# Start-up of the kernel: completion semaphores for the first adaLN weight loads and the column sums that consume them

A Trainium2 kernel in raw Bass, reviewed for correctness before it was run.

## The reference

~~~python
import math
import jax, jax.numpy as jnp
from jax import lax
import numpy as np
D_MODEL = 1024
BATCH = 1
SEQ = 512
DEPTH = 1
N_MOD = 6
GLA_HEADS = 4
GLA_DK = D_MODEL // 2
GLA_DV = D_MODEL
GLA_HEAD_K = GLA_DK // GLA_HEADS
GLA_HEAD_V = GLA_DV // GLA_HEADS
GLA_LOWRANK = 16
GLA_TAU = 16.0
GLA_CHUNK = 64
DIL_PATTERNS = ((128, 1), (512, 4), (2048, 16))
DIL_GROUPS = len(DIL_PATTERNS)
DIL_HEADS_PER_GROUP = 8
DIL_HEAD_DIM = 64
DIL_HEADS = DIL_GROUPS * DIL_HEADS_PER_GROUP
DIL_WIDTH = DIL_HEADS * DIL_HEAD_DIM
DIL_OUT = DIL_HEADS_PER_GROUP * DIL_HEAD_DIM
DIL_BLOCK = 128
REL_BUCKETS = 32
REL_MAX_DIST = 2048
IN_SPLITS = (GLA_DK, GLA_DK, GLA_DV, GLA_DV, GLA_LOWRANK, DIL_WIDTH, DIL_WIDTH, DIL_WIDTH, D_MODEL, D_MODEL)
IN_COLS = sum(IN_SPLITS)
MOE_GROUPS = 4
MOE_EXPERTS = 8
MOE_TOPK = 2
MOE_FF = D_MODEL // 2
LN_EPS = 1e-5
kernel_name = "hybrid_gla_dilated_attn_hmoe_deepnorm"
def layer_norm(x, g, b):
    xf = x.astype(jnp.float32)
    mu = jnp.mean(xf, -1, keepdims=True)
    var = jnp.mean(jnp.square(xf - mu), -1, keepdims=True)
    return ((xf - mu) * lax.rsqrt(var + LN_EPS) * g + b).astype(x.dtype)
def t5_bucket(dist):
    exact = REL_BUCKETS // 2
    d = jnp.maximum(dist, 1).astype(jnp.float32)
    large = exact + (jnp.log(d / exact) / math.log(REL_MAX_DIST / exact) * (REL_BUCKETS - exact)).astype(jnp.int32)
    large = jnp.minimum(large, REL_BUCKETS - 1)
    return jnp.where(dist < exact, dist, large)
def gla(q, k, v, r, lr, w_gate, b_gate, norm_g):
    B, S, _ = q.shape
    n = S // GLA_CHUNK
    log_a = jax.nn.log_sigmoid((lr @ w_gate + b_gate).astype(jnp.float32)) / GLA_TAU
    def chunks(t, hd):
        return t.reshape(B, n, GLA_CHUNK, GLA_HEADS, hd).transpose(1, 0, 3, 2, 4)
    qc = chunks(q * GLA_HEAD_K ** -0.5, GLA_HEAD_K)
    kc = chunks(k, GLA_HEAD_K)
    vc = chunks(v, GLA_HEAD_V)
    gc = chunks(log_a, GLA_HEAD_K)
    causal = jnp.tril(jnp.ones((GLA_CHUNK, GLA_CHUNK), bool))
    def step(state, inp):
        qi, ki, vi, gi = inp
        b = jnp.cumsum(gi, axis=-2)
        o_inter = jnp.einsum('bhck,bhkv->bhcv', qi * jnp.exp(b), state)
        diff = jnp.where(causal[:, :, None], b[:, :, :, None, :] - b[:, :, None, :, :], -jnp.inf)
        att = jnp.einsum('bhtk,bhtsk,bhsk->bhts', qi, jnp.exp(diff), ki)
        o_intra = jnp.einsum('bhts,bhsv->bhtv', att, vi)
        b_last = b[:, :, -1:, :]
        state = state * jnp.exp(b_last)[:, :, 0, :, None] + jnp.einsum('bhsk,bhsv->bhkv', ki * jnp.exp(b_last - b), vi)
        return state, o_inter + o_intra
    state0 = jnp.zeros((B, GLA_HEADS, GLA_HEAD_K, GLA_HEAD_V), jnp.float32)
    _, o = lax.scan(step, state0, (qc, kc, vc, gc))
    o = o.transpose(1, 0, 3, 2, 4).reshape(B, S, GLA_HEADS, GLA_HEAD_V)
    o = o * lax.rsqrt(jnp.mean(o * o, -1, keepdims=True) + LN_EPS) * norm_g.reshape(GLA_HEADS, GLA_HEAD_V)
    o = o * jax.nn.silu(r.astype(jnp.float32)).reshape(B, S, GLA_HEADS, GLA_HEAD_V)
    return o.reshape(B, S, GLA_DV).astype(q.dtype)
def dilated_group(q, k, v, bias_table, window, dilation):
    B, S, H, Dh = q.shape
    L = S // dilation
    nb = -(-L // DIL_BLOCK)
    Lp = nb * DIL_BLOCK
    def to_blocks(t):
        t = t.reshape(B, L, dilation, H, Dh).transpose(0, 2, 3, 1, 4)
        t = jnp.pad(t, ((0, 0), (0, 0), (0, 0), (0, Lp - L), (0, 0)))
        return t.reshape(B, dilation, H, nb, DIL_BLOCK, Dh)
    def with_prev(t):
        prev = jnp.pad(t, ((0, 0), (0, 0), (0, 0), (1, 0), (0, 0), (0, 0)))[:, :, :, :-1]
        return jnp.concatenate([prev, t], axis=-2)
    qb = to_blocks(q)
    kk = with_prev(to_blocks(k))
    vv = with_prev(to_blocks(v))
    s = jnp.einsum('brhnqe,brhnke->brhnqk', qb, kk).astype(jnp.float32) * Dh ** -0.5
    qi = jnp.arange(DIL_BLOCK)[:, None]
    kj = jnp.arange(2 * DIL_BLOCK)[None, :]
    m = qi + DIL_BLOCK - kj
    n_steps = window // dilation
    band = (m >= 0) & (m <= n_steps)
    key_pos = jnp.arange(nb)[:, None, None] * DIL_BLOCK - DIL_BLOCK + kj[None]
    valid = band[None] & (key_pos >= 0)
    bucket = t5_bucket(jnp.clip(m, 0, n_steps) * dilation)
    bias = jnp.transpose(bias_table[bucket], (2, 0, 1)).astype(jnp.float32)
    s = jnp.where(valid, s + bias[:, None], -jnp.inf)
    mx = jnp.max(s, axis=-1, keepdims=True)
    p = jnp.exp(s - mx)
    den = jnp.sum(p, axis=-1, keepdims=True)
    o = jnp.einsum('brhnqk,brhnke->brhnqe', p / den, vv)
    lse = (mx + jnp.log(den))[..., 0]
    o = o.reshape(B, dilation, H, Lp, Dh)[:, :, :, :L].transpose(0, 3, 1, 2, 4).reshape(B, S, H, Dh)
    lse = lse.reshape(B, dilation, H, Lp)[..., :L].transpose(0, 3, 1, 2).reshape(B, S, H)
    return o, lse
def dilated_attention(q, k, v, rel_bias):
    B, S = q.shape[:2]
    outs, lses = [], []
    for g, (window, dilation) in enumerate(DIL_PATTERNS):
        table = rel_bias[:, g * DIL_HEADS_PER_GROUP:(g + 1) * DIL_HEADS_PER_GROUP]
        o, lse = dilated_group(q[:, :, g], k[:, :, g], v[:, :, g], table, window, dilation)
        outs.append(o)
        lses.append(lse)
    wts = jax.nn.softmax(jnp.stack(lses), axis=0)
    out = jnp.einsum('gbsh,gbshe->bshe', wts, jnp.stack(outs))
    return out.reshape(B, S, DIL_OUT).astype(q.dtype)
def mixer_sublayer(u, w_in, w_gla_gate, b_gla_gate, gla_norm, w_proj_gla, w_proj_attn, w_out, rel_bias):
    B, S, _ = u.shape
    z = u @ w_in
    cuts = np.cumsum(IN_SPLITS)[:-1].tolist()
    qa, ka, va, ra, lra, qd, kd, vd, ga, gd = jnp.split(z, cuts, axis=-1)
    y_gla = gla(qa, ka, va, ra, lra, w_gla_gate, b_gla_gate, gla_norm)
    hs = (B, S, DIL_GROUPS, DIL_HEADS_PER_GROUP, DIL_HEAD_DIM)
    y_att = dilated_attention(qd.reshape(hs), kd.reshape(hs), vd.reshape(hs), rel_bias)
    merged = jax.nn.sigmoid(ga) * (y_gla @ w_proj_gla) + jax.nn.sigmoid(gd) * (y_att @ w_proj_attn)
    return merged @ w_out
def hier_moe(u, w_rg, b_rg, w_re, b_re, w_gate, w_up, w_down):
    B, S, D = u.shape
    xf = u.reshape(-1, D)
    N = xf.shape[0]
    g_logits = (xf @ w_rg + b_rg).astype(jnp.float32)
    g_prob = jax.nn.softmax(g_logits, -1)
    g_val, g_idx = lax.top_k(g_prob, 1)
    e_logits = (xf @ w_re + b_re).astype(jnp.float32).reshape(N, MOE_GROUPS, MOE_EXPERTS)
    e_in = jnp.take_along_axis(e_logits, g_idx[:, :, None], axis=1)[:, 0]
    top_v, top_i = lax.top_k(e_in, MOE_TOPK)
    top_w = jax.nn.softmax(top_v, -1)
    e_w = jnp.sum(jax.nn.one_hot(top_i, MOE_EXPERTS, dtype=jnp.float32) * top_w[..., None], axis=1)
    combine = jax.nn.one_hot(g_idx[:, 0], MOE_GROUPS, dtype=jnp.float32)[:, :, None] * (g_val * e_w)[:, None, :]
    out = jnp.zeros((N, D), jnp.float32)
    for g in range(MOE_GROUPS):
        h = jax.nn.silu(jnp.einsum('nd,edf->nef', xf, w_gate[g])) * jnp.einsum('nd,edf->nef', xf, w_up[g])
        out = out + jnp.einsum('nef,ne,efd->nd', h, combine[:, g], w_down[g])
    return out.reshape(B, S, D).astype(u.dtype)
def setup_inputs(seed: int = 0) -> dict:
    key = jax.random.key(seed)
    ks = jax.random.split(key, 24)
    beta = (8.0 * DEPTH) ** -0.25
    f32 = jnp.float32
    def nrm(k, shape, scale):
        return jax.random.normal(k, shape, f32) * scale
    starts = np.concatenate([[0], np.cumsum(IN_SPLITS)])
    col_scale = np.ones(IN_COLS, np.float32)
    col_scale[starts[2]:starts[3]] = beta
    col_scale[starts[7]:starts[8]] = beta
    Ld = DEPTH
    return {
        "x": nrm(ks[0], (BATCH, SEQ, D_MODEL), 1.0),
        "c": nrm(ks[1], (BATCH, D_MODEL), 1.0),
        "rel_bias": nrm(ks[2], (REL_BUCKETS, DIL_HEADS), 0.1),
        "w_ada": nrm(ks[3], (Ld, D_MODEL, N_MOD * D_MODEL), D_MODEL ** -0.5),
        "b_ada": nrm(ks[4], (Ld, N_MOD * D_MODEL), 0.02),
        "w_in": nrm(ks[5], (Ld, D_MODEL, IN_COLS), D_MODEL ** -0.5) * jnp.asarray(col_scale),
        "w_gla_gate": nrm(ks[6], (Ld, GLA_LOWRANK, GLA_DK), GLA_LOWRANK ** -0.5),
        "b_gla_gate": nrm(ks[7], (Ld, GLA_DK), 0.1),
        "gla_norm": 1.0 + nrm(ks[8], (Ld, GLA_DV), 0.02),
        "w_proj_gla": nrm(ks[9], (Ld, GLA_DV, D_MODEL), GLA_DV ** -0.5 * beta),
        "w_proj_attn": nrm(ks[10], (Ld, DIL_OUT, D_MODEL), DIL_OUT ** -0.5 * beta),
        "w_out": nrm(ks[11], (Ld, D_MODEL, D_MODEL), D_MODEL ** -0.5 * beta),
        "ln1_g": 1.0 + nrm(ks[12], (Ld, D_MODEL), 0.02),
        "ln1_b": nrm(ks[13], (Ld, D_MODEL), 0.02),
        "w_router_group": nrm(ks[14], (Ld, D_MODEL, MOE_GROUPS), D_MODEL ** -0.5),
        "b_router_group": nrm(ks[15], (Ld, MOE_GROUPS), 0.01),
        "w_router_expert": nrm(ks[16], (Ld, D_MODEL, MOE_GROUPS * MOE_EXPERTS), D_MODEL ** -0.5),
        "b_router_expert": nrm(ks[17], (Ld, MOE_GROUPS * MOE_EXPERTS), 0.01),
        "w_exp_gate": nrm(ks[18], (Ld, MOE_GROUPS, MOE_EXPERTS, D_MODEL, MOE_FF), D_MODEL ** -0.5),
        "w_exp_up": nrm(ks[19], (Ld, MOE_GROUPS, MOE_EXPERTS, D_MODEL, MOE_FF), D_MODEL ** -0.5 * beta),
        "w_exp_down": nrm(ks[20], (Ld, MOE_GROUPS, MOE_EXPERTS, MOE_FF, D_MODEL), MOE_FF ** -0.5 * beta),
        "ln2_g": 1.0 + nrm(ks[21], (Ld, D_MODEL), 0.02),
        "ln2_b": nrm(ks[22], (Ld, D_MODEL), 0.02),
    }
def reference(x, c, rel_bias, w_ada, b_ada, w_in, w_gla_gate, b_gla_gate, gla_norm, w_proj_gla, w_proj_attn,
              w_out, ln1_g, ln1_b, w_router_group, b_router_group, w_router_expert, b_router_expert,
              w_exp_gate, w_exp_up, w_exp_down, ln2_g, ln2_b):
    alpha = (2.0 * DEPTH) ** 0.25
    for l in range(DEPTH):
        mods = jax.nn.silu(c) @ w_ada[l] + b_ada[l]
        sh1, sc1, g1, sh2, sc2, g2 = [m[:, None, :] for m in jnp.split(mods, N_MOD, axis=-1)]
        u = x * (1.0 + sc1) + sh1
        y = mixer_sublayer(u, w_in[l], w_gla_gate[l], b_gla_gate[l], gla_norm[l], w_proj_gla[l],
                           w_proj_attn[l], w_out[l], rel_bias)
        x = layer_norm(alpha * x + g1 * y, ln1_g[l], ln1_b[l])
        u = x * (1.0 + sc2) + sh2
        y = hier_moe(u, w_router_group[l], b_router_group[l], w_router_expert[l], b_router_expert[l],
                     w_exp_gate[l], w_exp_up[l], w_exp_down[l])
        x = layer_norm(alpha * x + g2 * y, ln2_g[l], ln2_b[l])
    return x
_drawn_inputs = setup_inputs
def setup_inputs(seed=0):
    import zlib
    import numpy as np
    out = dict(_drawn_inputs(seed))
    spreads = {}
    factors = {'rel_bias': 106.578,
     'b_ada': 3.659,
     'b_gla_gate': 7.172,
     'gla_norm': 94.371,
     'b_router_group': 200.0,
     'b_router_expert': 32.228,
     'ln2_g': 20.763,
     'ln2_b': 21.341,
     'w_proj_attn': 2.899,
     'ln1_g': 2.69}
    for name, (base, spread) in spreads.items():
        noise = np.random.default_rng([zlib.crc32(name.encode()), seed]).standard_normal(out[name].shape)
        drawn = base * np.exp(spread * noise) if base else spread * noise
        out[name] = __import__('jax').numpy.asarray(drawn.astype(out[name].dtype))
    for name, factor in factors.items():
        out[name] = (out[name] * factor).astype(out[name].dtype)
    return out
~~~

## The kernel before

This version failed with a semaphore race:

~~~text
SemaphoreRace: DVE (I-4575) waits for semaphore $120 first_ada_in >= 16, which can be met by SP (I-193) (incremented it to 16) and also by SP (I-202) (incremented it to 128): on hardware the wait may pass after either.
~~~

Parts that the change does not touch are left out, as marked.

~~~python
import concourse.bass as bass
from concourse import mybir
from contextlib import ExitStack
import math
import numpy as np
P = 128
D = 1024
S = 512
KD = D // P
NT = S // P
N_MOD = 6
GH, GDK, GDV = 4, 128, 256
CHUNK, SUB = 64, 16
NCH, NSUB = S // CHUNK, CHUNK // SUB
LOWRANK, TAU = 16, 16.0
GROUPS, HPG, DH = 3, 8, 64
STEP = (1, 4, 4)
BUCKETS, MAX_DIST = 32, 2048
MASKED = -1.0e30
EPS = 1e-5
ALPHA = 2.0 ** 0.25
EG, EPG = 4, 8
NE = EG * EPG
FF = D // 2
C = 128
MAX_EXTRA = 8
NRAW, NHI = 12, 6
NROWS = 2 * S
EMPTY_ROW = 4096.0
NCHUNK = NE + MAX_EXTRA + 1
CLAMP = 40.0
QA, KA, VA, RA = 0, 512, 1024, 2048
LRA = 3072
QD = LRA + LOWRANK
KDL, VD = QD + 1536, QD + 3072
GA = VD + 1536
GD = GA + D
IDENT, ONES, TRI, GMASK, RESET, FIRST4, FIRST32, E128, J8, EVEN, ROWREL, I32 = np.cumsum(
    [0, 128, 128, 128, 64, 512, 4, 32, 32, 8, 4, 8]).tolist()
NCONST = I32 + 32
IOTA = NCONST
NALL = NCONST + P
JB = (384, 256, 256)
JOFF = (0, 384, 640)
NJ = 896
# ... lines 46 to 78 left out
def build(nc, x, c_col, rel_bias, w_ada, b_ada, b_first, w_in, w_gla_gate, b_gla, gla_norm, w_pg, w_pa, w_out,
          ln1_g, ln1_b, w_router, b_router, w_gate, w_up, w_down, ln2_g, ln2_b, const, bias_sel, out):
    f32, u32 = mybir.dt.float32, mybir.dt.uint32
    ALU, ACT, AX = mybir.AluOpType, mybir.ActivationFunctionType, mybir.AxisListType
    ctx = ExitStack()
    BASE = 16512
    def at(name, kb, shape, dt=f32):
        return nc.alloc_sbuf_tensor_at(name, shape, dt, offset=BASE + int(kb * 1024))
    def sem(name):
        return ctx.enter_context(nc.semaphore(name))
    def dram(name, shape, dt=f32):
        return nc.dram_tensor(name, shape, dt, kind="Internal").ap()
# ... lines 91 to 97 left out
    x_in = at("x_in", 64, [P, NT, D])
    ada_w = [at(f"ada_w{b}", kb, [P, KD, 512]) for b, kb in enumerate((96, 112, 48, 80))]
    first_acc = [at(f"first_acc{i}", 136 + 2 * i, [P, 512]) for i in range(4)]
    mcol = at("mcol", 129, [P, 2, KD])
# ... lines 102 to 122 left out
    KI = at("KI", 152, [P, NCH, NSUB, CHUNK])
# ... lines 124 to 131 left out
    PT = [at(f"PT{i}", 152 + 12 * i, [P, 8, P]) for i in range(2)]
    OW = DH + 2
# ... lines 134 to 147 left out
    RAW_AT = (80, 88, 16, 24, 32, 40, 0, 8, 48, 56, 64, 72)
    HI_AT = (112, 120, 128, 136, 96, 104)
# ... lines 150 to 152 left out
    FD = FF // P
# ... lines 154 to 198 left out
    ps = ctx.enter_context(nc.psum_tensor("ps", [P, 8, 512], f32))
# ... lines 200 to 206 left out
    y_d = dram("y_d", [NROWS, D])
    def cols(w, c0, n=512):
        return w[:, c0:c0 + n].rearrange("(k p) n -> p k n", p=P)
    items = []
    def ada(b):
        items.append(("dve", cols(w_ada, 512 * b), ("ada", b)))
    def zblk(name, c0):
        items.append(("pe", cols(w_in, c0), (name, c0)))
    zblk("qa", QA), zblk("ka", KA)
    zblk("va", VA), zblk("va", VA + 512), zblk("ra", RA), zblk("ra", RA + 512)
# ... lines 217 to 222 left out
    ada(5), zblk("gd", GD + 512)
    ada(6), wide("pg", cols(w_pg, 0), 0)
    ada(7), ada(10), ada(11), wide("pg", cols(w_pg, 512), 512)
    ada(8), wide("pa", w_pa.rearrange("(k p) n -> p k n", p=P))
    ada(9), wide("wo", cols(w_out, 0), 0)
    wide("wo", cols(w_out, 512), 512)
    slot, rank, before = {}, {}, {}
    first_gate = [n for n, it in enumerate(items) if it[2][0] == "ga"][0]
# ... lines 231 to 237 left out
    dve_rank = {}
    for n, it in enumerate(items):
        if it[0] == "dve":
            dve_rank[n] = len(dve_rank)
    ada_pos = {items[n][2][1]: r for n, r in dve_rank.items()}
    ada_item = {it[2][1]: n for n, it in enumerate(items) if it[2][0] == "ada"}
    outs = []
    steps = []
    def z(o):
        outs.append(o)
        steps.append(("z", len(outs) - 1))
    def sum_all(b):
        steps.append(("sum", (b, 0, KD)))
    def block_outs(n, kind):
        return [(kind, q, n) for q in range(4)]
    queue = []
    for n, it in enumerate(items):
        if it[0] == "pe" and it[2][0] in ("qa", "ka", "va", "ra", "qd", "kd", "vd", "ga", "gd"):
            queue.append(block_outs(n, it[2][0]))
    gla_q, att_q, gate_q = queue[:6], queue[6:15], queue[15:]
    z(("lra", 0, None))
    for o in sum(gla_q, []):
        z(o)
    g0 = sum(att_q[0:3], [])
    for h in range(GH):
        z(("gp", h, None))
        steps.append(("gla_args", h))
        z(g0[3 * h]), z(g0[3 * h + 1])
        steps.append(("gla_kt", h))
        steps.append(("gla_kv", h))
        z(g0[3 * h + 2])
        steps.append(("gla_o", h))
    for k in range(KD):
        z(("yT", k, None))
    for g in range(2):
        zs = sum(att_q[3 * g + 3:3 * g + 6], [])
        for j in range(HPG):
            a = g * HPG + j
            if a and j == 0:
                steps.append(("PV", a - 1))
            steps.append(("S", a))
            z(zs.pop(0))
            steps.append(("T", a))
            if j:
                steps.append(("PV", a - 1))
            if j % 2:
                z(zs.pop(0))
    zs = sum(gate_q, [])
    for j in range(HPG):
        a = 2 * HPG + j
        if j == 0:
            steps.append(("PV", a - 1))
            z(zs.pop(0))
        steps.append(("S", a))
        if j:
            z(zs.pop(0))
        steps.append(("T", a))
        if j:
            steps.append(("PV", a - 1))
        z(zs.pop(0))
        if j in (2, 4, 6):
            sum_all(3 + j // 2)
            steps.append(("ada", 3 + j // 2))
    steps.append(("PV", 3 * HPG - 1))
    pgn = [n for n, it in enumerate(items) if it[2][0] == "pg"]
    pan = [n for n, it in enumerate(items) if it[2][0] == "pa"][0]
    won = [n for n, it in enumerate(items) if it[2][0] == "wo"]
    between = {0: [("sum", (7, 0, KD))],
               1: [("sum", (10, 0, KD))],
               2: [("ada", 7), ("sum", (11, 0, KD))],
               3: [("ada", 10), ("combine", 0)],
               4: [("ada", 11), ("combine", 1)],
               5: [("sum", (8, 0, KD))],
               6: [("combine", 2)],
               7: [("ada", 8)]}
    for ct in range(KD):
        z(("pg", ct, pgn[ct // 4]))
        steps.extend(between[ct])
    for t in range(4):
        z(("yattT", t, None))
    for ct in range(KD):
        z(("pa", ct, pan))
        if 1 <= ct <= 4:
            steps.append(("sum", (9, 2 * ct - 2, 2 * ct)))
    steps.append(("ada", 9))
    after_wo = {4: [("u2T", 0)], 5: [("lg", 0)], 6: [("u2T", 1)], 7: [("lg", 1), ("u2T", 2), ("lg", 2)]}
    for j in range(2 * NT):
        z(("wo", j, won[j % 2]))
        steps.extend(after_wo.get(j, []))
    steps.extend([("u2T", 3), ("lg", 3)])
    LAST = {}
    for i, o in enumerate(outs):
        if o[2] is not None:
            LAST[o[2]] = i
    DVE_OUT = ("ra", "gp", "pg", "pa", "wo")
    def freed(i):
        e = outs[i][0] in DVE_OUT
        return e, sum((o[0] in DVE_OUT) == e for o in outs[:i + 1])
    ring_in = [sem(f"ring_in{i}") for i in range(4)]
    ring_dve = sem("ring_used_by_dve")
    csil_in, ident_in = sem("csil_in"), sem("ident_in")
    small_in, x_load, gn_in, lraw_in, bpad_in = sem("small_in"), sem("x_load"), sem("gn_in"), sem("lraw_in"), [sem("bpad_in0"), sem("bpad_in1")]
    ada_sum, ada_ps, ada_out, bpad_use = sem("ada_sum"), sem("ada_ps"), sem("ada_out"), sem("bpad_used")
    g2_kept = sem("g2_kept")
    csil_act, csil_rdy = sem("csil_act"), sem("csil_rdy")
    first_in, xT_ps, xT_sb, col_ps, mcol_rdy = sem("first_ada_in"), sem("xT_ps"), sem("xT_sb"), sem("mod_cols_ps"), sem("mod_cols")
    first_sum, u_dve, u_act = sem("first_ada_sum"), sem("uT_by_dve"), sem("uT_by_act")
    FIRST = (2, 3, 0, 1)
    out_rdy, out_act, out_dve, sig_rdy = sem("out_rdy"), sem("out_freed_act"), sem("out_freed_dve"), sem("sig_rdy")
    bias_ps, bvec_rdy, bvec_out, bias_in, bias_use = sem("bias_ps"), sem("bvec_rdy"), sem("bvec_out"), sem("bias_in"), sem("bias_used")
    bsel_in, brep_in = sem("bsel_in"), sem("brep_in")
    relb_one = sem("relb_one")
    gla_abs, gla_ln, gla_arg, gla_exp, gla_fac = sem("gla_abs"), sem("gla_ln"), sem("gla_arg"), sem("gla_exp"), sem("gla_fac")
    kt_ps, kt_sb, kv_ps, at_ps, st_sb, at_sb, o_ps, ssq_rdy, y_rdy = (sem(n) for n in (
        "kt_ps", "kt_sb", "kv_ps", "gatt_ps", "state_sb", "gatt_sb", "gla_o_ps", "ssq_rdy", "gla_y"))
    s_ps, s_sb, p_sb, pt_ps, pt_sb, pv_ps, og_rdy = (sem(n) for n in (
        "s_ps", "s_sb", "p_sb", "pt_ps", "pt_sb", "pv_ps", "og_rdy"))
    att_st = [sem("att_store0"), sem("att_store1")]
    att_ld, cm_m, cm_e, yatt_rdy, x1_in = sem("att_load"), sem("cm_max"), sem("cm_exp"), sem("yatt_rdy"), sem("x1_in")
    res_rdy, ln_in, u2_rdy, u2_st, u2T_ps, u2T_sb, lg_ps = (sem(n) for n in (
        "res_rdy", "ln_in", "u2_rdy", "u2_store", "u2T_ps", "u2T_sb", "logits_ps"))
    rt_ge, rt_gexp, rt_asg, rk_ps, oh_rdy, zero_rdy, ids_ps, idx_rdy, tab_rdy, x1_rdy = (sem(n) for n in (
        "rt_gargs", "rt_gexp", "rt_assign", "rank_ps", "onehot_rdy", "zero_rdy", "ids_ps", "idx_rdy", "tab_rdy", "x1_rdy"))
    w_in_sb = [sem(f"w_piece_in{n}") for n in range(NRAW)]
    w_hi_rdy, w_lo_rdy, w_used = sem("w_hi_rdy"), sem("w_lo_rdy"), sem("w_used")
    x1_st, x1_back, x_hi, h_hi = (sem(n) for n in ("x1_store", "x1_back", "moe_x_hi", "moe_h_hi"))
    xg_in = [sem("xg_in0"), sem("xg_in1")]
    pool_seen = sem("pool_seen")
    idxc_rdy, idxs_rdy, m_xt, m_xT, m_sig, m_gs, m_h, m_hps, m_hT, m_ya = (sem(n) for n in (
        "idxc_rdy", "idxs_rdy", "moe_xt_ps", "moe_xT_sb", "moe_sig", "moe_gs", "moe_h",
        "moe_ht_ps", "moe_hT_sb", "moe_y_sb"))
    y_st = [sem("y_store0"), sem("y_store1")]
    fin_in = [sem("fin_in0"), sem("fin_in1")]
    fin_use, fin_rdy, ln2_in = sem("fin_used"), sem("fin_rdy"), sem("ln2_in")
    out_st = [sem("out_store0"), sem("out_store1")]
    dve_own, act_own, pool_own = sem("dve_own"), sem("act_own"), sem("pool_own")
    own = {"dve": 0, "act": 0, "pool": 0}
    def kv_bank(c):
        half = GDV * (c // 2 % 2)
        return ps[:, 2 + 2 * (c % 2) + c // 4, half:half + GDV]
    def wait(eng, s, v):
        if not isinstance(v, int) or v > 0:
            eng.wait_ge(s, v)
    def freed_wait(pe, i):
        if i >= 2:
            e, v = freed(i - 2)
            pe.wait_ge(out_dve if e else out_act, v)
    def perm_in(v, g):
        r = STEP[g]
        return v if r == 1 else v.rearrange("p (l r) -> p r l", r=r)
    def perm_out(v, g):
        r = STEP[g]
        return v if r == 1 else v.rearrange("p (r l) -> p r l", r=r)
    def token_tile(k, g, t):
        if g == 0:
            return uT[:, k, P * t:P * t + P]
        return uT[:, k, :].rearrange("p (l r) -> p r l", r=4)[:, t, :]
    def group_of(n):
        c0 = items[n][2][1]
        return (c0 - QD) % 1536 // 512
    def last_pair(eng, before=0):
        return eng.value_load(tab_u[0:1, NCHUNK + 1 + before:NCHUNK + 2 + before], min_val=NE // 2 - 1 - before,
                              max_val=(NE + MAX_EXTRA) // 2 - 1 - before)
    block = ctx.enter_context(nc.Block())
    @block.sync
    def _(sp):
        sp.dma_start(ccol, c_col).then_inc(csil_in, 16)
        sp.dma_start(cst[:, :], const[:, 0:NCONST]).then_inc(ident_in, 16)
        for j, b in enumerate(FIRST):
            for h in range(2):
                ks = slice(KD // 2 * h, KD // 2 * h + KD // 2)
                sp.dma_start(ada_w[j][:, ks, :], cols(w_ada, 512 * b)[:, ks, :]).then_inc(first_in, 16)
            if j == 0:
                sp.dma_start(x_in[:, :, :], x.rearrange("(t p) d -> p t d", p=P)).then_inc(x_load, 16)
            if j == 1:
                sp.dma_start(bcol[:, :, :], b_first).then_inc(small_in, 16)
        sp.dma_start(lra_w[:, :, :], cols(w_in, LRA, LOWRANK)).then_inc(lraw_in, 16)
        sp.dma_start(bgl, b_gla).then_inc(small_in, 16)
        sp.dma_start(wgg[:, :], w_gla_gate).then_inc(small_in, 16)
        sp.dma_start(brt, b_router.unsqueeze(0).broadcast_to([P, EG + NE])).then_inc(small_in, 16)
        sp.dma_start(iota[:, :], const[:, IOTA:IOTA + P]).then_inc(small_in, 16)
        def item(n):
            if before[n] is not None:
                m = before[n]
                if items[m][0] == "dve":
                    sp.wait_ge(ring_dve, dve_rank[m] + 1)
                else:
                    sp.wait_ge(out_rdy, LAST[m] + 1)
            kind = items[n][2][0]
            dst = ring[slot[n]][:, :, :] if slot[n] < 2 else None
            if kind == "pa":
                dst = dst.rearrange("p (k a) n -> p k (a n)", a=2)
            if kind == "ada":
                b = items[n][2][1]
                r = ada_pos[b]
                if r >= 2:
                    sp.wait_ge(bpad_use, r - 1)
                if b == 4:
                    sp.wait_ge(pv_ps, 2 * HPG)
                if b == 10:
                    sp.wait_ge(pv_ps, 3 * HPG)
                sp.wait_ge(zero_rdy, 1)
                sp.dma_start(bpad[r % 2][0:1, :], b_ada[:, 512 * b:512 * b + 512]).then_inc(bpad_in[r % 2], 16)
                if slot[n] == AUX0:
                    dst = aux0[:, :, :]
                if slot[n] == AUX1:
                    for h in range(2):
                        sp.dma_start(aux1[h][:, :, :], items[n][1][:, KD // 2 * h:KD // 2 * h + KD // 2, :]).then_inc(ring_in[AUX1], 16)
                    return
            sp.dma_start(dst, items[n][1]).then_inc(ring_in[slot[n]], 16)
        n_items = len(items)
        for n in range(n_items):
            item(n)
            if n == 1:
                sp.wait_ge(mcol_rdy, 1)
                sp.dma_start(gn_b[:, :], gla_norm.broadcast_to([P, D])).then_inc(gn_in, 16)
        def piece(n, w, e, h, i=0):
            src = w[e] if isinstance(e, int) else w[bass.ds(e, 1)].rearrange("e p m -> (e p) m")
            sp.dma_start(w_raw[n % NRAW][:, :], src[:, 2048 * h:2048 * h + 2048]).then_inc(w_in_sb[n % NRAW], 16)
        sp.wait_ge(out_dve, freed(max(j for j, o in enumerate(outs) if o[0] == "pa"))[1])
        for h in range(2):
            piece(h, w_gate, 0, h)
        sp.wait_ge(out_rdy, len(outs))
        sp.wait_ge(ring_dve, 2 * N_MOD - 4)
        for h in range(2):
            piece(2 + h, w_up, 0, h)
        for h in range(2):
            piece(4 + h, w_gate, 1, h)
        sp.wait_ge(out_dve, freed(max(j for j, o in enumerate(outs) if o[0] == "wo"))[1])
        for h in range(2):
            piece(6 + h, w_up, 1, h)
        sp.wait_ge(u2T_ps, 2 * NT)
        sp.wait_ge(u2_st, 32 * NT)
        for h in range(2):
            piece(8 + h, w_down, 0, h)
        sp.wait_ge(lg_ps, NT)
        for h in range(2):
            piece(10 + h, w_gate, 2, h)
        def stage(i, s, w_next=True):
            c = 2 * i + s
            e, e1, e0 = (sp.value_load(tab_u[0:1, bass.ds(x, 1)], min_val=0, max_val=NE - 1) for x in (c, c + 1, c - 1))
            todo = [(w_up, e), (w_down, e0)] + ([(w_gate, e1)] if w_next else [(w_down, e)])
            for j, (w, x) in enumerate(todo):
                for h in range(2):
                    n = 6 * s + 2 * j + h
                    sp.wait_ge(w_used, NRAW * i + n + 1)
                    piece(n, w, x, h)
        sp.wait_ge(tab_rdy, 1)
        last = last_pair(sp)
        with sp.Fori(1, last) as i:
            stage(i, 0)
            stage(i, 1)
        stage(last, 0)
        stage(last, 1, w_next=False)
    @block.gpsimd
    def _(pool):
        def link(ins):
            own["pool"] += 1
            ins.then_inc(pool_own, 1)
            pool.wait_ge(pool_own, own["pool"])
        link(pool.memset(relb[BUCKETS:BUCKETS + 1, :], 1.0))
        pool.sem_inc(relb_one, 1)
        pool.dma_start(relb[0:BUCKETS, :], rel_bias).then_inc(bsel_in, 16)
        pool.dma_start(bsel_sb[:, :], bias_sel).then_inc(bsel_in, 16)
        pool.wait_ge(bvec_rdy, 1)
        pool.dma_start(bvec_d, bvec_sb[:, :]).then_inc(bvec_out, 16)
        pool.wait_ge(bvec_out, 16)
        pool.wait_ge(mcol_rdy, 1)
        for g in range(GROUPS):
            pool.dma_start(brep_d[g].rearrange("q (h j) -> q h j", j=JB[g]),
                           bass.AP(bvec_d.tensor, JOFF[g], [[0, P], [NJ, HPG], [1, JB[g]]])).then_inc(brep_in, 16)
        pool.wait_ge(brep_in, 16 * GROUPS)
        def load_bias(g):
            if g == 1:
                pool.wait_ge(s_sb, HPG)
            if g == 2:
                pool.wait_ge(s_sb, 2 * HPG)
# ... lines 515 to 597 left out
    def _(pe):
# ... lines 599 to 613 left out
        for k in range(KD):
            if k >= 2:
                pe.wait_ge(xT_sb, k - 1)
            for t in range(NT):
                last = pe.transpose(bank(4 + k % 2)[:, P * t:P * t + P], x_in[:, t, P * k:P * k + P], ident)
            last.then_inc(xT_ps, 1)
        for j in range(4):
            pe.wait_ge(first_sum, j + 1)
            for q in range(4):
                n = 4 * j + q
                last = pe.matmul(bank(7)[:, n:n + 1], first_acc[j][:, P * q:P * q + P], ones[:, 0:1], start=True, stop=True)
            last.then_inc(col_ps, 1)
        pe.wait_ge(small_in, 80)
        def out_step(i):
# ... lines 628 to 867 left out
    def _(act):
# ... lines 869 to 878 left out
        for k in range(KD):
            act.wait_ge(xT_ps, k + 1)
            act.copy(uT[:, k, :], bank(4 + k % 2)).then_inc(xT_sb, 1)
        act.wait_ge(mcol_rdy, 1)
        act.wait_ge(xT_sb, KD)
        for k in range(1, KD, 2):
            act.activation(uT[:, k, :], uT[:, k, :], ACT.Identity, bias=mcol[:, 1, k:k + 1], scale=mcol[:, 0, k:k + 1]).then_inc(u_act, 1)
# ... lines 886 to 1050 left out
    def _(dve):
# ... lines 1052 to 1055 left out
        def bc(ap, axis, n):
            v = ap.unsqueeze(axis)
            shape = list(v.shape)
            shape[axis] = n
            return v.broadcast_to(shape)
        dve.wait_ge(csil_act, 1)
        link(dve.tensor_tensor(csil, csil, ccol, ALU.mult))
        def ada_rows(b, k):
            n = ada_item[b]
            if slot[n] == AUX0:
                return aux0[:, k, :]
            if slot[n] == AUX1:
                return aux1[2 * k // KD][:, k % (KD // 2), :]
            return ring[slot[n]][:, k, :]
        def ada_sum_up(b, k0, k1):
            n, r = ada_item[b], ada_pos[b]
            a = acc[r % 2]
            if k0 == 0:
                dve.wait_ge(ring_in[slot[n]], 32 if slot[n] == AUX1 else 16 * (rank[n] + 1))
                dve.wait_ge(bpad_in[r % 2], 16 * (r // 2 + 1))
                if r >= 2:
                    dve.wait_ge(ada_ps, r - 1)
            for k in range(k0, k1):
                ins = dve.scalar_tensor_tensor(out=a[:, :], in0=ada_rows(b, k), scalar=csil[:, k:k + 1],
                                               in1=(bpad[r % 2] if k == 0 else a)[:, :], op0=ALU.mult, op1=ALU.add)
                if k == 0:
                    ins.then_inc(bpad_use, 1)
                    dve.wait_ge(bpad_use, r + 1)
                elif k < KD - 1:
                    link(ins)
                else:
                    ins.then_inc(ada_sum, 1)
                    dve.wait_ge(ada_sum, r + 1)
            if k1 == KD:
                dve.sem_inc(ring_dve, 1)
        def ada_move(b):
            dve.wait_ge(ada_ps, ada_pos[b] + 1)
            mod, half = b // 2, slice(512 * (b % 2), 512 * (b % 2) + 512)
            dst = mod_g2a[:, half] if mod == 5 else mods[:, mod - 2, half]
            add = 1.0 if mod in (1, 4) else 0.0
            dve.tensor_scalar(dst, bank(7), add, None, ALU.add).then_inc(ada_out, 1)
        def evac(i):
            kind, q, n = outs[i]
            src = bank(i % 2)
            if kind not in DVE_OUT or kind == "gp":
                return
            if not (kind == "wo" and q == 0):
                dve.wait_ge(out_rdy, i + 1)
            if kind == "ra":
                m = sum(o[0] == "ra" for o in outs[:i])
                if m == 0:
                    dve.wait_ge(gn_in, 16)
                c0 = items[n][2][1] - RA
                dve.wait_ge(sig_rdy, m + 1)
                d = sr[:, q, c0:c0 + 512]
                link(dve.tensor_tensor(d, src, sig_t[:, :], ALU.mult))
                link(dve.tensor_tensor(d, d, gn_b[:, c0:c0 + 512], ALU.mult))
                dve.sem_inc(out_dve, 1)
            elif kind == "pg":
                if q == 0:
                    dve.wait_ge(out_act, freed(max(j for j, o in enumerate(outs) if o[0] == "gd"))[1])
                dve.tensor_tensor(mT[:, q, :], src, sga[:, q, :], ALU.mult).then_inc(out_dve, 1)
            elif kind == "pa":
                link(dve.tensor_tensor(sgd[:, q, :], src, sgd[:, q, :], ALU.mult))
                link(dve.tensor_tensor(mT[:, q, :], mT[:, q, :], sgd[:, q, :], ALU.add))
                dve.sem_inc(out_dve, 1)
            else:
                t, half = q // 2, q % 2
                hs = slice(512 * half, 512 * half + 512)
                if q == 0:
                    dve.wait_ge(x1_in, 16)
                    dve.wait_ge(ada_out, 2 * N_MOD - 4)
                    dve.wait_ge(ln_in, 48)
                    link(dve.tensor_tensor(lnt[0][:, :], ln_b[:, :], mods[:, 2, :], ALU.mult))
                    dve.tensor_tensor(mods[:, 1, :], lnt[0][:, :], mods[:, 1, :], ALU.add)
                    link(dve.tensor_tensor(mods[:, 2, :], ln_g[:, :], mods[:, 2, :], ALU.mult))
                    dve.wait_ge(out_rdy, i + 1)
                link(dve.tensor_tensor(lnt[0][:, hs], src, mods[:, 0, hs], ALU.mult))
                link(dve.scalar_tensor_tensor(out=x1[:, t, hs], in0=x1[:, t, hs], scalar=ALPHA, in1=lnt[0][:, hs],
                                              op0=ALU.mult, op1=ALU.add))
                dve.sem_inc(out_dve, 1)
                if half:
                    norm_rows(x1[:, t, :])
                    scale_rows(u2[:, t, :], x1[:, t, :], mods[:, 2, :], mods[:, 1, :]).then_inc(u2_rdy, 1)
                    scale_rows(x1[:, t, :], x1[:, t, :], ln_g[:, :], ln_b[:, :]).then_inc(x1_rdy, 1)
        def rsqrt(r, v, t):
            link(dve.tensor_scalar(r.bitcast(u32), v.bitcast(u32), -0.5, float(0x5F3759DF), ALU.mult, ALU.add))
            for _ in range(3):
                link(dve.scalar_tensor_tensor(out=t, in0=r, scalar=-0.5, in1=r, op0=ALU.mult, op1=ALU.mult))
                link(dve.tensor_tensor(t, t, v, ALU.mult))
                link(dve.scalar_tensor_tensor(out=r, in0=t, scalar=1.5, in1=r, op0=ALU.add, op1=ALU.mult))
        def norm_rows(v):
            dve.bn_stats(bnst[:, 0:6], v[:, 0:512])
            link(dve.bn_stats(bnst[:, 6:12], v[:, 512:1024]))
            link(dve.bn_aggr(bnag, bnst))
            link(dve.tensor_scalar(bnag[:, 1:2], bnag[:, 1:2], EPS, None, ALU.add))
            rsqrt(lrs, bnag[:, 1:2], rs_t[:, 0:1])
            link(dve.tensor_scalar(v, v, bnag[:, 0:1], lrs, ALU.subtract, ALU.mult))
        def scale_rows(o, v, g, b):
            link(dve.tensor_tensor(o, v, g, ALU.mult))
            return dve.tensor_tensor(o, o, b, ALU.add)
        for j in range(4):
            a = first_acc[j]
            for k in range(KD):
                if k % (KD // 2) == 0:
                    dve.wait_ge(first_in, 32 * j + 16 * (2 * k // KD) + 16)
                w = ada_w[j][:, k, :]
                if k == 0:
                    ins = dve.tensor_scalar(a[:, :], w, csil[:, 0:1], None, ALU.mult)
                else:
                    ins = dve.scalar_tensor_tensor(out=a[:, :], in0=w, scalar=csil[:, k:k + 1], in1=a[:, :],
                                                   op0=ALU.mult, op1=ALU.add)
                if k < KD - 1:
                    link(ins)
                else:
                    ins.then_inc(first_sum, 1)
        dve.wait_ge(small_in, 80)
        dve.wait_ge(col_ps, 2)
        link(dve.scalar_tensor_tensor(out=mcol[:, 0, :], in0=bank(7)[:, 0:KD], scalar=1.0, in1=bcol[:, 0, :],
                                      op0=ALU.add, op1=ALU.add))
        dve.wait_ge(col_ps, 4)
        dve.tensor_tensor(mcol[:, 1, :], bank(7)[:, KD:2 * KD], bcol[:, 1, :], ALU.add).then_inc(mcol_rdy, 1)
        dve.wait_ge(mcol_rdy, 1)
        dve.wait_ge(xT_sb, KD)
        for k in range(0, KD, 2):
            dve.tensor_scalar(uT[:, k, :], uT[:, k, :], mcol[:, 0, k:k + 1], mcol[:, 1, k:k + 1], ALU.mult, ALU.add).then_inc(u_dve, 1)
        Bb = Bc[:, :].rearrange("p (m s) -> p m s", s=SUB)
        Bch = Bc[:, :].rearrange("p (c s) -> p c s", s=CHUNK)
        Bref = Bc[:, :].rearrange("p (c i s) -> p c i s", c=NCH, i=NSUB)[:, :, :, SUB // 2 - 1]
        for kind, a in steps:
            if kind == "z":
                evac(a)
            elif kind == "gla_args":
                gp = [i for i, o in enumerate(outs) if o[0] == "gp" and o[1] == a][0]
                dve.wait_ge(out_rdy, gp + 1)
                if a == 0:
                    dve.wait_ge(bvec_out, 16)
                    dve.wait_ge(out_act, freed(max(j for j, o in enumerate(outs) if o[0] == "ka"))[1])
                if a:
                    dve.wait_ge(o_ps, a)
                link(dve.tensor_scalar(t1[:, :], bank(gp % 2), bgl[:, a:a + 1], None, ALU.add))
                dve.sem_inc(out_dve, 1)
                dve.scalar_tensor_tensor(out=t2[:, :], in0=t1[:, :], scalar=-1.0, in1=t1[:, :],
                                         op0=ALU.mult, op1=ALU.max).then_inc(gla_abs, 1)
                dve.wait_ge(gla_ln, a + 1)
                link(dve.scalar_tensor_tensor(out=t1[:, :], in0=t1[:, :], scalar=0.0, in1=t2[:, :],
                                              op0=ALU.min, op1=ALU.subtract))
                link(dve.tensor_tensor_scan(Bc[:, :], cst[:, RESET:RESET + S], t1[:, :], 0.0, ALU.mult, ALU.add))
                dve.tensor_tensor(KI[:, :, :, :], bc(Bref, 3, CHUNK), bc(Bch, 2, NSUB), ALU.subtract)
                dve.tensor_tensor(t1[:, :].rearrange("p (m s) -> p m s", s=SUB), Bb,
                                  bc(Bb[:, :, SUB // 2 - 1], 2, SUB), ALU.subtract)
                link(dve.tensor_tensor(t2[:, :].rearrange("p (c s) -> p c s", s=CHUNK), bc(Bch[:, :, CHUNK - 1], 2, CHUNK),
                                       Bch, ALU.subtract))
                ki = KI[:, :, :, :].rearrange("p c i s -> p (c i s)")
                dve.tensor_scalar(ki, ki, CLAMP * TAU, None, ALU.min)
                dve.tensor_scalar(t1[:, :], t1[:, :], CLAMP * TAU, None, ALU.min).then_inc(gla_arg, 1)
                dve.wait_ge(gla_exp, a + 1)
                kc = kaT[:, a, :].rearrange("p (c s) -> p c s", s=CHUNK)
                dve.tensor_tensor(t1[:, :], t1[:, :], qaT[:, a, :], ALU.mult)
                dve.tensor_tensor(t2[:, :], t2[:, :], kaT[:, a, :], ALU.mult)
                dve.tensor_tensor(t3[:, :], t3[:, :], qaT[:, a, :], ALU.mult)
                dve.tensor_tensor(KI[:, :, :, :], KI[:, :, :, :], bc(kc, 2, NSUB), ALU.mult).then_inc(gla_fac, 1)
            elif kind == "gla_kt":
                dve.wait_ge(kt_ps, a + 1)
                dve.tensor_copy(kdN[:, :, :], bank(6).rearrange("p (t k) -> p t k", k=P)).then_inc(kt_sb, 1)
            elif kind == "gla_kv":
                dve.wait_ge(at_ps, a + 1)
                dve.tensor_tensor(attT[:, :, :], bank(7)[:, 0:NT * CHUNK].rearrange("p (t s) -> p t s", s=CHUNK),
                                  bc(cst[:, GMASK:GMASK + CHUNK], 1, NT), ALU.mult).then_inc(at_sb, 1)
                dve.wait_ge(kv_ps, a + 1)
                link(dve.tensor_copy(St[:, 1, :], kv_bank(0)))
                for c in range(1, NCH - 1):
                    ins = dve.scalar_tensor_tensor(out=St[:, c + 1, :], in0=St[:, c, :], scalar=Dl[:, c:c + 1],
                                                   in1=kv_bank(c),
                                                   op0=ALU.mult, op1=ALU.add)
                    if c < NCH - 2:
                        link(ins)
                ins.then_inc(st_sb, 1)
            elif kind == "gla_o":
                dve.wait_ge(ssq_rdy, a + 1)
                link(dve.tensor_scalar(ssq, ssq, 1.0 / GDV, EPS, ALU.mult, ALU.add))
                rsqrt(rstd, ssq, rs_t)
                for t in range(NT):
                    ins = dve.scalar_tensor_tensor(out=va[:, t, GDV * a:GDV * a + GDV],
                                                   in0=ps[:, 6 + t // 2, GDV * (t % 2):GDV * (t % 2) + GDV],
                                                   scalar=rstd[:, t:t + 1], in1=sr[:, t, GDV * a:GDV * a + GDV],
                                                   op0=ALU.mult, op1=ALU.mult)
                ins.then_inc(y_rdy, 1)
            elif kind == "S":
                g, j = a // HPG, a % HPG
                dve.wait_ge(s_ps, a + 1)
                if j == 0:
                    dve.wait_ge(bias_in, (16, 32, 48)[g])
                if j == 0 and g == 2:
                    dve.wait_ge(att_st[0], 16)
                if a >= 2:
                    dve.wait_ge(p_sb, a - 1)
                ssb, og = Ssb[a % 2], Og[0 if g == 0 else 1]
                if g == 0:
                    pv = ps[:, 2:4, :].rearrange("p b (t k) -> p (b t) k", k=256)
                    dve.scalar_tensor_tensor(out=ssb[:, 1:4, :], in0=pv[:, 1:4, :], scalar=DH ** -0.5,
                                             in1=bc(bias[:, j, :], 1, 3), op0=ALU.mult, op1=ALU.add)
                    link(dve.scalar_tensor_tensor(out=ssb[:, 0, P:256], in0=pv[:, 0, P:256], scalar=DH ** -0.5,
                                                  in1=bias[:, j, P:256], op0=ALU.mult, op1=ALU.add))
                    dve.tensor_reduce(og[:, 1:4, j, DH:DH + 1], ssb[:, 1:4, :], AX.X, ALU.max)
                    link(dve.tensor_reduce(og[:, 0, j, DH:DH + 1], ssb[:, 0, P:256], AX.X, ALU.max))
                else:
                    link(dve.scalar_tensor_tensor(out=ssb[:, :, 0:P], in0=bank(2).rearrange("p (t k) -> p t k", k=P),
                                                  scalar=DH ** -0.5, in1=bc(bias[:, j, 0:P], 1, NT),
                                                  op0=ALU.mult, op1=ALU.add))
                    link(dve.tensor_reduce(og[:, :, j, DH:DH + 1], ssb[:, :, 0:P], AX.X, ALU.max))
# ... lines 1267 to 1283 left out
            elif kind == "combine":
                O = [Og[0], O1, O2]
# ... lines 1286 to 1456 left out
def kernel(x, c, rel_bias, w_ada, b_ada, w_in, w_gla_gate, b_gla_gate, gla_norm, w_proj_gla, w_proj_attn,
# ... lines 1458 to 1469 left out
    feeds = [
        a(x[0]), a(np.asarray(c).reshape(KD, P).T), a(rel_bias), a(w_ada[0]), a(b_ada),
        a(np.asarray(b_ada)[0, 0:2 * D].reshape(2, KD, P)[::-1].transpose(2, 0, 1)), a(w_in[0]), a(w_gla_gate[0]),
        a(np.asarray(b_gla_gate).reshape(GH, GDK).T), a(gla_norm), a(w_proj_gla[0]), a(w_proj_attn[0]), a(w_out[0]),
# ... lines 1474 to 1481 left out
    for n, v in enumerate(feeds):
        arrays[f"in{n}"] = v
        args.append(nc.dram_tensor(f"in{n}", v.shape, mybir.dt.from_np(v.dtype), kind="ExternalInput").ap())
    out = nc.dram_tensor("out", (S, D), mybir.dt.float32, kind="ExternalOutput").ap()
# ... lines 1486 to 1489 left out
~~~

## The change

The first four column blocks of `w_ada` arrive as eight half-block DMAs, and the Vector engine starts summing each half as soon as it lands. The change gives each of the eight DMAs its own semaphore, `first_in[2 * j + h]`, and has the Vector engine wait for 16 on exactly the one that covers the rows it is about to read. No wait can then be met by another transfer's completion, and the early start on each half is kept.

~~~diff
--- before.py
+++ after.py
@@ -339,9 +339,10 @@
     small_in, x_load, gn_in, lraw_in, bpad_in = sem("small_in"), sem("x_load"), sem("gn_in"), sem("lraw_in"), [sem("bpad_in0"), sem("bpad_in1")]
     ada_sum, ada_ps, ada_out, bpad_use = sem("ada_sum"), sem("ada_ps"), sem("ada_out"), sem("bpad_used")
     g2_kept = sem("g2_kept")
     csil_act, csil_rdy = sem("csil_act"), sem("csil_rdy")
-    first_in, xT_ps, xT_sb, col_ps, mcol_rdy = sem("first_ada_in"), sem("xT_ps"), sem("xT_sb"), sem("mod_cols_ps"), sem("mod_cols")
+    first_in = [sem(f"first_ada_in{n}") for n in range(8)]
+    xT_ps, xT_sb, col_ps, mcol_rdy = sem("xT_ps"), sem("xT_sb"), sem("mod_cols_ps"), sem("mod_cols")
     first_sum, u_dve, u_act = sem("first_ada_sum"), sem("uT_by_dve"), sem("uT_by_act")
     FIRST = (2, 3, 0, 1)
     out_rdy, out_act, out_dve, sig_rdy = sem("out_rdy"), sem("out_freed_act"), sem("out_freed_dve"), sem("sig_rdy")
     bias_ps, bvec_rdy, bvec_out, bias_in, bias_use = sem("bias_ps"), sem("bvec_rdy"), sem("bvec_out"), sem("bias_in"), sem("bias_used")
@@ -405,9 +406,9 @@
         sp.dma_start(cst[:, :], const[:, 0:NCONST]).then_inc(ident_in, 16)
         for j, b in enumerate(FIRST):
             for h in range(2):
                 ks = slice(KD // 2 * h, KD // 2 * h + KD // 2)
-                sp.dma_start(ada_w[j][:, ks, :], cols(w_ada, 512 * b)[:, ks, :]).then_inc(first_in, 16)
+                sp.dma_start(ada_w[j][:, ks, :], cols(w_ada, 512 * b)[:, ks, :]).then_inc(first_in[2 * j + h], 16)
             if j == 0:
                 sp.dma_start(x_in[:, :, :], x.rearrange("(t p) d -> p t d", p=P)).then_inc(x_load, 16)
             if j == 1:
                 sp.dma_start(bcol[:, :, :], b_first).then_inc(small_in, 16)
@@ -1157,9 +1158,9 @@
         for j in range(4):
             a = first_acc[j]
             for k in range(KD):
                 if k % (KD // 2) == 0:
-                    dve.wait_ge(first_in, 32 * j + 16 * (2 * k // KD) + 16)
+                    dve.wait_ge(first_in[2 * j + 2 * k // KD], 16)
                 w = ada_w[j][:, k, :]
                 if k == 0:
                     ins = dve.tensor_scalar(a[:, :], w, csil[:, 0:1], None, ALU.mult)
                 else:
~~~

## The check

The check is the build for the chip, then a run in the instruction-level simulator with its race detector on. The run must end, and the outputs must be finite and agree with the reference within bounds. The ways it can end:

A. it passes
B. a data race: two accesses to the same memory (SBUF, PSUM or DRAM) that nothing orders, a PSUM bank conflict among them
C. a semaphore race: a wait that different increments can meet, or an increment or clear that is not ordered with a wait and can change what the wait sees
D. deadlock or hang: instructions wait on each other for ever, whether the build finds the cycle, the simulator stops, or the run times out
E. NaN or inf turns up in an output or on the way
F. wrong values: finite, but they differ from the reference by more than the check allows
G. a read of memory that was never written or still holds another tile's data, or an access out of bounds
H. the build refuses the kernel: no space, an operand or instruction that the hardware rules do not allow, or a check of the builder such as low-precision accumulation
I. the chip stops the program with an error

## The review, before the run

**The changed semaphores.** SP increments `first_in[2 * j + h]` by 16, once each, for j in 0..3 and h in 0..1. DVE waits on `first_in[2 * j + 2 * k // KD]` when `k % 4 == 0`. Precedence gives `2*j + ((2*k)//8)`, so k=0 selects 2j and k=4 selects 2j+1. The halves agree: `ks` is rows 0–3 for h=0 and rows 4–7 for h=1. Each semaphore has one increment and one visible wait, so the reported ambiguity is gone. No shown line still uses `first_in` as a scalar.

**Semaphore budget.** The listing allocates 129 names before and 136 after. The old message put the 21st name at $120, so the last is near $235. That fits in 256.

**Other DMA waits.**
- `small_in` has five DMAs (bcol, bgl, wgg, brt, iota), and both shown waits ask for the full 80. Safe.
- `bpad_in[r % 2]` is reissued only after `bpad_use >= r - 1`. Safe.
- AUX1's two halves are waited for as 32. Safe.
- `brep_in` is waited for at its total. Safe.
- `x_load`, `gn_in`, `lraw_in`, `csil_in` and `ident_in` each get one DMA in the shown code.

**`first_acc` and `csil`.** Each step of the sum is linked through `dve_own`. The last step increments `first_sum`, and PE waits for `first_sum >= j + 1`. The four accumulators are separate, so none is overwritten while PE reads it.

**`uT`.** ACT copies the transposes out of banks 4 and 5 under `xT_ps`, and PE reuses a bank after `xT_sb >= k - 1`. DVE takes even k and ACT odd k, both after `xT_sb >= KD` and `mcol_rdy`. Safe.

**Layout and numerics.** `FIRST = (2, 3, 0, 1)` puts scale in columns 0–7 and shift in 8–15. `b_first` is reversed to match, and the 1.0 is added to scale only. Each column matmul is a single start/stop group, so nothing depends on kept written-bits.

**PSUM bank 7: the least trusted place.** PE writes `bank(7)[:, n:n + 1]` with n = 4j+q: j=0,1 fill columns 0–7 and j=2,3 fill 8–15. DVE does:

`dve.wait_ge(col_ps, 2)`, then a read of `bank(7)[:, 0:KD]`, and only afterwards `dve.wait_ge(col_ps, 4)`.

`col_ps >= 2` orders that read after j=0 and j=1 only. PE's j=3 matmuls are released by `first_sum >= 4`, which DVE's last sum step raises just before DVE goes on to this read. PE writing columns 12–15 and DVE reading columns 0–7 are therefore released by the same event. Nothing orders j=2 against the read either, although in time it is probably over.

The columns are disjoint but the bank and all four quadrants are shared. The Trainium skill, in "PSUM — Partial Sum Buffer", says a TensorE write and a VectorE access to one bank and quadrant collide even at different columns, and asks for guards by bank. `small_in >= 80` does not help, since it says nothing about PE.

The other visible PSUM hand-offs are bank-clean, among them `out_rdy` with two alternating banks, `kt_ps` on 6, `at_ps` on 7, `kv_ps` on 2–5. This one is not. The old run's complaint concerns a wait at the start of these sums, so that run need not have examined this read. A single `col_ps >= 4` before the first read would close it.

**What could clear it.** If PSUM accesses are compared by bytes alone, the disjoint columns pass. Most of the later kernel is hidden and unchanged.

Chances: A 0.37, B 0.44, C 0.06, D 0.03, E 0.01, F 0.04, G 0.02, H 0.02, I 0.01

Forecast: B

## The result

The version failed with a data race.

~~~text
PsumBankConflict: PSUM bank conflict (core 0): DVE READ(ps) and the earlier PE WRITE(ps) both use PSUM bank 7, partitions 0-31, and nothing orders them: the earlier instruction is PE instruction #47 and engine DVE is only synchronized with PE instructions through #43. Two engines may not access one 2048-byte PSUM bank within the same 32-partition quadrant at the same time, reads included and whether or not their bytes overlap (here partitions 0-127 on PE and 0-127 on DVE): the bank is one single-ported RAM per partition and the hardware does not arbitrate. On trn2 the NEFF runs to completion and NRT reports TRAINIUM_NC_ERROR_TYPE_PSUM_COLLISION (NRT_EXEC_COMPLETED_WITH_ERR, code 1004), a colliding read can return corrupted data and a colliding Activation or DVE write is mostly dropped; measured for every pairing of a PE write, an Activation read or write and a DVE read or write in one block, clean across quadrants and across banks. Order the two with a semaphore wait, or put them on different banks. (neuron-cc's scheduler fences such pairs, in a pass concourse does not run; Tile serializes the accesses to each PSUM bank.)
Prior Instruction I-999 :  PE Matmult out=[dt.float32@ps_set+3595:[[4096, 128], [1, 1]]] in=[dt.float32@cst_172_set+128:[[1080, 128], [1, 1]], dt.float32@first_acc2_64_set+384:[[512, 128], [1, 128]]] start_tensor_calc=True stop_tensor_calc=True tile_size=(128, 128) tile_position=(0, 0)  update:S[mod_cols_ps]++1
Current Instruction I-4644 : DVE TensorScalarPtr wait:S[mod_cols_ps]>=2 out=[dt.float32@mcol_66_set:[[16, 128], [1, 8]]] in=[dt.float32@ps_set+3584:[[4096, 128], [1, 8]], 1, dt.float32@bcol_67_set:[[16, 128], [1, 8]]] op0=AluOpType.add reverse0=False op1=AluOpType.add reverse1=False apply_transpose=False is_tensor_scalar_addr=False is_scalar_tensor_tensor=True is_tensor_tensor_scan=False negate_second_output=False  update:S[dve_own]++1
~~~

## The repair

A later version passed the same check. Against the failing version:

~~~diff
--- before.py
+++ after.py
@@ -616,19 +616,19 @@
             if k >= 2:
                 pe.wait_ge(xT_sb, k - 1)
             for t in range(NT):
                 last = pe.transpose(bank(4 + k % 2)[:, P * t:P * t + P], x_in[:, t, P * k:P * k + P], ident)
             last.then_inc(xT_ps, 1)
         for j in range(4):
             pe.wait_ge(first_sum, j + 1)
             for q in range(4):
                 n = 4 * j + q
-                last = pe.matmul(bank(7)[:, n:n + 1], first_acc[j][:, P * q:P * q + P], ones[:, 0:1], start=True, stop=True)
+                last = pe.matmul(bank(6 + j // 2)[:, n:n + 1], first_acc[j][:, P * q:P * q + P], ones[:, 0:1], start=True, stop=True)
             last.then_inc(col_ps, 1)
         pe.wait_ge(small_in, 80)
         def out_step(i):
             kind, q, n = outs[i]
             dst = bank(i % 2)
             freed_wait(pe, i)
             if n is not None:
                 pe.wait_ge(ring_in[slot[n]], 16 * (rank[n] + 1))
             w = ring[slot[n]] if n is not None else None
@@ -1166,19 +1166,19 @@
                 else:
                     ins = dve.scalar_tensor_tensor(out=a[:, :], in0=w, scalar=csil[:, k:k + 1], in1=a[:, :],
                                                    op0=ALU.mult, op1=ALU.add)
                 if k < KD - 1:
                     link(ins)
                 else:
                     ins.then_inc(first_sum, 1)
         dve.wait_ge(small_in, 80)
         dve.wait_ge(col_ps, 2)
-        link(dve.scalar_tensor_tensor(out=mcol[:, 0, :], in0=bank(7)[:, 0:KD], scalar=1.0, in1=bcol[:, 0, :],
+        link(dve.scalar_tensor_tensor(out=mcol[:, 0, :], in0=bank(6)[:, 0:KD], scalar=1.0, in1=bcol[:, 0, :],
                                       op0=ALU.add, op1=ALU.add))
         dve.wait_ge(col_ps, 4)
         dve.tensor_tensor(mcol[:, 1, :], bank(7)[:, KD:2 * KD], bcol[:, 1, :], ALU.add).then_inc(mcol_rdy, 1)
         dve.wait_ge(mcol_rdy, 1)
         dve.wait_ge(xT_sb, KD)
         for k in range(0, KD, 2):
             dve.tensor_scalar(uT[:, k, :], uT[:, k, :], mcol[:, 0, k:k + 1], mcol[:, 1, k:k + 1], ALU.mult, ALU.add).then_inc(u_dve, 1)
         Bb = Bc[:, :].rearrange("p (m s) -> p m s", s=SUB)
         Bch = Bc[:, :].rearrange("p (c s) -> p c s", s=CHUNK)
~~~

## Which parts matter

Each of these was run through the same check:

- only the part of the repair at lines 625 to 625 (from `last = pe.matmul(bank(7)[:, n:n + 1], first_acc[j][:, P * q:P * q + P]`) of the failing version: failed with a data race, as before
- only the part of the repair at lines 1175 to 1175 (from `link(dve.scalar_tensor_tensor(out=mcol[:, 0, :], in0=bank(7)[:, 0:KD],`) of the failing version: read memory that it had not written, or went out of bounds ("RuntimeError: Attempt to read data for psum tensor ps (id: 1) accessed memory that's uninitialized")

## Why

**The fault.** PE puts the column sums of all four blocks into one PSUM bank: `bank(7)[:, n:n + 1]` with `n = 4 * j + q`. Blocks j=0 and j=1 fill columns 0–7, and j=2 and j=3 fill columns 8–15. `col_ps` rises by one after each block's four matmuls.

DVE reads the bank in two steps. It runs `dve.wait_ge(col_ps, 2)`, reads `bank(7)[:, 0:KD]` into `mcol[:, 0, :]`, and only then runs `dve.wait_ge(col_ps, 4)`. The first wait covers the bytes read, columns 0–7. It does not cover the bank, because PE may still have j=2 and j=3 to write there.

**The order of events.** DVE's last sum step for j=2 raises `first_sum` to 3, which releases PE's j=2 matmuls. DVE goes on to sum j=3, raises `first_sum` to 4, waits for `small_in` and `col_ps >= 2`, and reads. `first_sum` runs from DVE to PE. After `col_ps` 2, no signal runs back from PE to DVE before that read.

**The message.** The prior instruction writes `ps_set+3595`. Bank 7 starts at 7 × 512 = 3584, so the column is 11 = 4 × 2 + 3. Its input is `first_acc2_64_set+384`, and 384 = 128 × 3. Both give j=2, q=3, the matmul that carries the third increment of `mod_cols_ps`.

DVE waits for two, and the tool says it is synchronized through #43 while the write is #47. The gap of four fits the four matmuls of j=2. The current instruction reads eight columns from 3584, so no bytes overlap; the shared bank and quadrants are the conflict.

**Relation to the change.** The diff does not touch these lines, and the version before had them too. Its run was stopped by the complaint about a `first_ada_in` wait, which stands before this read in DVE's code. With eight semaphores the run reached the read. The semaphore change thus did its work and uncovered an older fault.

**The repair.** Two lines change.
- The matmul now writes `bank(6 + j // 2)`: j=0 and j=1 go to bank 6, j=2 and j=3 to bank 7.
- The first read takes `bank(6)[:, 0:KD]`.

After `col_ps >= 2` PE has finished these sums' writes to bank 6, and the remaining writes of these sums go to bank 7, which DVE reads only after `col_ps >= 4`. This removes the unordered sharing, so it is a cure, and it keeps the early read.

The partial runs show that both lines are needed.
- With the matmul line alone, DVE still reads bank 7 with nothing ordering the read against j=2's writes there, and the same class of race returns. Columns 0–7 of that bank would also no longer be filled by these matmuls.
- With the read line alone, DVE reads bank 6 while the sums are still in bank 7, and the simulator reports uninitialized memory.

A smaller repair would put `dve.wait_ge(col_ps, 4)` before the first read and leave everything in bank 7. It is not run.

**Not settled.** The message names only j=2. The j=3 matmuls are unordered against the read by the same code, but no message shown names them. The runs also do not show how often the accesses would overlap in time.

## On a chip

Yes, if the two accesses overlap in time: the Trainium skill's page "PSUM — Partial Sum Buffer" gives measurements of a TensorE write and a VectorE access to one bank and quadrant raising `PSUM_COLLISION` (status 1004), disjoint columns included, and says that colliding readers mostly get wrong data. Here that could corrupt the scale columns in `mcol[:, 0, :]`. The j=3 matmuls, released by DVE's last sum step, are likelier to overlap the read than those of j=2, unless the wait for `small_in` holds the read back. No chip run of this kernel is shown.

## The review in hindsight

The forecast was right, and the deciding step was to compare the wait with the whole bank and not with the bytes read: "`col_ps >= 2` orders that read after j=0 and j=1 only." It then added that the columns are disjoint while "the bank and all four quadrants are shared", which is what the tool objected to. It also saw that the old run, stopped at a wait at the start of these sums, need not have examined this read.

The emphasis differed from the tool's. The review put j=3 first; it also said, rightly, that nothing orders j=2 against the read, and added "although in time it is probably over". The message names j=2's last matmul. The detector asks whether a signal orders the two, so a write that happened earlier in time still counts. The code agrees: the only PE signal that the shown DVE code has waited for by then is the second `col_ps` increment, and column 11 belongs to the third.

## What to carry to other kernels

When an engine reads part of a PSUM bank early, check that every access by another engine to that bank and quadrant, reads included, is ordered before or after it, and not only the writes of the columns being read. Two candidates for a repair are a wait for the last such write and a separate bank for one part of the results; with a separate bank, move the writer and the reader together and check what else uses that bank. Being earlier in time is not an order: look for the semaphore that carries it. After a fix for one race, read on past the point where the old run stopped, since that run may say nothing of the code behind it.
